# A change to a kernel

A Trainium2 kernel in Tile. Each change is traced through the code before it is run; then its result is given, and at the end why.

## The inputs

From the reference program:

~~~python
D_MODEL = 1024
BATCH = 1
SEQ = 512
DEPTH = 1
DEC_BATCH = 8
DEC_SEQ = 4
PAST_LEN = 4096
PAGE_SIZE = 128
CHUNK = 128
D_A = D_MODEL
GROUPS_A = 8
GW_A = D_A // GROUPS_A
HEAD_B = 64
D_B = D_MODEL
H_B = D_B // HEAD_B
DECAY_LORA = 64
ICLR_LORA = 64
GATE_LORA = 128
H_C = 4
D_C = D_MODEL
DH_C = D_C // H_C
N_MEM = 256
D_FF = 4 * D_MODEL
N_BRANCH = 3
P_SHIFT = 3 * D_B + DECAY_LORA + ICLR_LORA + GATE_LORA
P_IN = 2 * D_A + P_SHIFT + D_C + N_BRANCH * D_MODEL
RMS_EPS = 1e-6
LN_EPS = 1e-5
GN_EPS = 64e-5
kernel_name = "gmlp_rwkv7_memxattn_hybrid_step"
_first_inputs = setup_inputs
_narrow_inputs = setup_inputs
~~~

The reference program's inputs, by name, type and shape:

~~~text
x_prompt: float32 [1, 512, 1024]
x_sample: float32 [8, 4, 1024]
mem_prompt: float32 [1, 256, 1024]
cache_mem_k: float32 [1, 8, 256, 4, 256]
cache_mem_v: float32 [1, 8, 256, 4, 256]
state_shift: float32 [1, 8, 3328]
state_wkv: float32 [1, 8, 16, 64, 64]
norm1_g: float32 [1, 1024]
w_in: float32 [1, 1024, 9472]
shift_mu: float32 [1, 3328]
ln_v_g: float32 [1, 1024]
ln_v_b: float32 [1, 1024]
sg_w: float32 [1, 8, 128, 128]
sg_b: float32 [1, 8, 128]
w0: float32 [1, 1024]
w_w2: float32 [1, 64, 1024]
a0: float32 [1, 1024]
w_a2: float32 [1, 64, 1024]
w_g2: float32 [1, 128, 1024]
k_k: float32 [1, 1024]
k_a: float32 [1, 1024]
r_k: float32 [1, 16, 64]
lnx_g: float32 [1, 1024]
lnx_b: float32 [1, 1024]
mem_norm_g: float32 [1, 1024]
w_mem_k: float32 [1, 1024, 1024]
w_mem_v: float32 [1, 1024, 1024]
w_branch: float32 [1, 3, 1024, 1024]
w_out: float32 [1, 1024, 1024]
norm2_g: float32 [1, 1024]
w_up: float32 [1, 1024, 4096]
w_down: float32 [1, 4096, 1024]
norm_f_g: float32 [1024]
~~~

## The kernel

This version passes the check below. Parts that the changes do not touch are left out, as marked.

~~~python
import math
import re
from collections import deque
from contextlib import ExitStack
import concourse.bass as bass
import concourse.tile as tile
from concourse import mybir
from concourse.masks import make_identity
F32 = mybir.dt.float32
F32R = mybir.dt.float32r
AF = mybir.ActivationFunctionType
ALU = mybir.AluOpType
# ... lines 13 to 15 left out
T = 544
TP = 512
# ... lines 18 to 20 left out
CH = 32
NCH = TP // CH
# ... lines 23 to 44 left out
class Shape:
# ... lines 46 to 61 left out
    def unsqueeze(self, i):
        return self.view(self.shape[:i] + (1,) + self.shape[i:])
    def to_broadcast(self, shape):
        return self.view(shape)
    def rearrange(self, pattern, **sizes):
        left, right = (re.findall(r"\(([^)]*)\)|(\w+)", x) for x in pattern.split("->"))
        for (g, one), n in zip(left, self.shape):
            names = g.split() or [one]
            rest = [x for x in names if x not in sizes]
            for x in rest:
                sizes[x] = n // math.prod(sizes[y] for y in names if y not in rest)
        return self.view([math.prod(sizes[x] for x in (g.split() or [one])) for g, one in right])
class ShapePool(Dry):
    def tile(self, shape, dt, name=None, tag=None, bufs=None):
        return Shape(shape, dt)
# ... lines 77 to 113 left out
            t = self.tensor(name, out, aps, "tile_position" in k or aps[1].shape[0] == 64)
# ... lines 115 to 150 left out
class ModelContext(Dry):
    def tile_pool(self, name=None, bufs=1, space=None, **kwargs):
# ... lines 153 to 155 left out
        self.seq, self.picks, self.slots, self.lo = [], [], [], []
    def replay(self):
        self.picks, self.slots, self.lo = iter(self.picks), iter(self.slots), iter(self.lo)
# ... lines 159 to 235 left out
NOW, DONE = "now", "done"
def AFTER(t):
    return ("after", t)
def PAUSE(t):
    return ("pause", t)
# ... lines 241 to 243 left out
        self.ready, self.flag, self.done = 0.0, None, False
class Sched:
    def __init__(self, plan, model):
        self.plan, self.model = plan, model
        self.flags = set()
        self.times = {}
    def flag(self, name):
        self.flags.add(name)
        if self.model:
            self.times[name] = self.model.done
# ... lines 254 to 296 left out
def body(nc, tc, io, plan, dry, dbg=None):
# ... lines 298 to 300 left out
    sch = Sched(plan, nc.model if dry else None)
    V, S, G, PE = nc.vector, nc.scalar, nc.gpsimd, nc.tensor
    cp = ctx.enter_context(tc.tile_pool(name="const", bufs=1))
    wp_ = ctx.enter_context(tc.tile_pool(name="weights", bufs=2))
    ap_ = ctx.enter_context(tc.tile_pool(name="acts", bufs=1))
    dp = ctx.enter_context(tc.tile_pool(name="dram", bufs=1, space=bass.MemoryType.DRAM))
    def sb(pool, shape, name, dt=F32, tag=None, bufs=None):
        return pool.tile(list(shape), dt, name=name, tag=tag or name, **({} if bufs is None else dict(bufs=bufs)))
    pools = {}
    slots = []
# ... lines 311 to 327 left out
    def take():
        if dry:
            plan.slots.append([0])
            at = len(plan.slots) - 1
            while min(slots) > nc.model.free["pe"] + 0.01:
                plan.slots[at][0] += 1
                yield AFTER(max(0.05, min(slots) - nc.model.free["pe"]) if min(slots) < 1e9 else 0.2)
        else:
            for _ in range(next(plan.slots)[0]):
                yield NOW
        return pt()
    def pt_free(i):
        if dry:
# ... lines 341 to 346 stand in the diff
    src = {k: io[k] for k in ("memk", "memv", "win", "br", "wout", "up", "down")}
    W = Weights(nc, WPool(), src, plan, dry)
    vec = sb(cp, [128, NVEC], "vec")
    nc.sync.dma_start(vec, io["vec"])
    def vc(n, j):
        return vec[:, VEC[n] + j:VEC[n] + j + 1]
    ident = sb(cp, [128, 128], "ident")
    ones = sb(cp, [128, 128], "ones")
    bones = sb(cp, [128, 128], "bones")
    eps = sb(cp, [128, 4], "eps")
    omu = sb(cp, [128, 26], "omu")
    hv = sb(cp, [128, 40], "hv")
# ... lines 359 to 365 stand in the diff
    shs = sb(cp, [128, 26, 9], "shs")
    sst = sb(cp, [128, 26, 8], "sst")
    V.memset(ones, 1.0 / D)
    V.memset(eps[:, 0:1], RMS_EPS)
    V.memset(eps[:, 1:2], 1e-12)
    if not dry:
        make_identity(nc, ident)
    def affine(tl, pattern, op, base, mult):
        G.affine_select(out=tl, in_=tl, pattern=pattern, compare_op=op, fill=0.0, base=base, channel_multiplier=mult)
    def late_consts():
        nc.scalar.dma_start(sst, io["sst"])
# ... lines 377 to 380 left out
        V.tensor_scalar(omu, vec[:, VEC["mu"]:VEC["mu"] + 26], -1.0, 1.0, op0=ALU.mult, op1=ALU.add)
        V.tensor_scalar(hv[:, 0:8], vec[:, VEC["w0"]:VEC["w0"] + 8], 0.5, None, op0=ALU.mult)
        V.tensor_scalar(hv[:, 8:16], vec[:, VEC["a0"]:VEC["a0"] + 8], 0.5, None, op0=ALU.mult)
        V.tensor_scalar(hv[:, 16:24], vec[:, VEC["ka"]:VEC["ka"] + 8], 0.5, None, op0=ALU.mult)
        V.tensor_scalar(hv[:, 24:32], vec[:, VEC["ka"]:VEC["ka"] + 8], -1.0, 1.0, op0=ALU.mult, op1=ALU.add)
        V.tensor_scalar(hv[:, 32:40], vec[:, VEC["kk"]:VEC["kk"] + 8], 0.5, None, op0=ALU.mult)
        V.memset(smask, 1.0)
# ... lines 388 to 394 stand in the diff
            r = slice(32 * q, 32 * q + 32)
            affine(m4[r, 0:32], [[1, 32]], ALU.is_ge, 0, -1)
            affine(m4[r, 32:64], [[1, 32]], ALU.is_gt, 0, -1)
# ... lines 398 to 404 stand in the diff
                m4s[:, 32 * a:32 * a + 32].rearrange("p (b t) -> p b t", t=4),
                m4[:, 32 * a:32 * a + 32].rearrange("p (b t) -> p b t", t=4),
                bmask.unsqueeze(2).to_broadcast([128, 8, 4]), op=ALU.mult)
# ... lines 408 to 410 left out
    def flush():
        for p in list(pending):
            p[0].pop(0)()
            if not p[0]:
                pending.remove(p)
                if p[1] is not None:
                    pt_free(p[1])
    def trunk(key, xh, xl, evac, halves=HALVES, needs=None):
        ps, slot = yield from take()
        for kt in range(KT):
            if kt % 4 == 0:
                hi, lo = W.begin((*key, kt // 4))
            c = slice(kt % 4 * 128, kt % 4 * 128 + 128)
            for i, (w, x) in enumerate(((hi, xh), (hi, xl), (lo, xh))):
# ... lines 425 to 430 stand in the diff
                flush()
            if kt < KT - 1:
                yield NOW
        if needs and needs not in sch.flags:
            yield ("when", needs)
        late = evac(ps)
        if not isinstance(late, tuple):
            pt_free(slot)
        else:
            if late[1]:
                pt_free(slot)
            late, free = late
            pending.append((late if isinstance(late, list) else [late], None if free else slot))
        yield NOW
    jobs = [deque() for _ in range(3)]
    def trunk_stream():
        while True:
            job = next((q.popleft() for q in jobs if q and q[0][0]()), None)
            if job is None:
                flush()
                if "drain" in sch.flags and not any(jobs):
                    return
                yield AFTER(0.4)
# ... lines 454 to 458 left out
    def sum_bc(lhsT, rhs, ps=None):
        sl = None
# ... lines 461 to 464 left out
        if sl is not None:
            pt_free(sl)
# ... lines 467 to 505 left out
        G.tensor_tensor(sqm[k], memt[k], memt[k], op=ALU.mult)
        S.activation(mh[k], memt[k], AF.Copy, scale=vc("mg", k))
# ... lines 508 to 542 left out
    def norm1_stream():
# ... lines 544 to 550 left out
        for k in range(0, KT, 2):
            sq = acc[0] if k == 0 else sb(xp, [128, T], "n1sq0", bufs=2)
            S.activation(sq, xt[k], AF.Square)
            yield AFTER(N1_STEP) if k < 6 else DONE
            if k:
                V.tensor_tensor(acc[0], acc[0], sq, op=ALU.add)
        yield AFTER(N1_STEP)
        V.tensor_tensor(acc[0], acc[0], acc[1], op=ALU.add)
# ... lines 559 to 562 left out
        ps, sl = yield from take()
# ... lines 564 to 566 left out
        S.copy(recb, rec.unsqueeze(2).to_broadcast([128, 5, 128]))
# ... lines 568 to 570 left out
        S.copy(rs, ps[:, 256:800])
        pt_free(sl)
        yield DONE
        h = [None] * KT
        for k in range(KT + 2):
            if k > 1:
                G.tensor_tensor(hl[k - 2], h[k - 2], hh[k - 2], op=ALU.subtract)
            if 0 < k <= KT:
                S.copy(hh[k - 1], h[k - 1])
# ... lines 580 to 582 left out
            yield PAUSE(1.35)
# ... lines 584 to 586 left out
    psum(3)
    p2 = ExitStack()
    rp = p2.enter_context(tc.tile_pool(name="rwkv", bufs=1, reuse_waits="tile"))
# ... lines 590 to 607 stand in the diff
    G.memset(PP[:, :, 0:1], 1.0)
    G.memset(PQ[:, :, 0:1], 1.0)
    for i in range(2):
        for q in (0, 64):
            V.tensor_copy(CTs[i][q:q + 32, :, 0:32],
                          ident[q:q + 32, q:q + 32].unsqueeze(1).to_broadcast([32, 32, 32]))
            G.memset(CTs[i][q:q + 32, :, 32:64], 0.0)
    def shift(ps, j, t, after=None):
        mu = vc("mu", j)
        pss = ps[:, 768:800].rearrange("p (b t) -> p b t", t=4)
        S.activation(t, ps[:, 256:800], AF.Copy, scale=omu[:, j:j + 1])
        S.copy(shs[:, j, 0:1], ps[:, 767:768])
        S.copy(shs[:, j, 1:9], pss[:, :, 3])
        def late():
            V.scalar_tensor_tensor(t[:, 1:TP], ps[:, 256:767], mu, t[:, 1:TP], op0=ALU.mult, op1=ALU.add)
            ts = t[:, TP:T].rearrange("p (b t) -> p b t", t=4)
            V.scalar_tensor_tensor(ts[:, :, 1:4], pss[:, :, 0:3], mu, ts[:, :, 1:4], op0=ALU.mult, op1=ALU.add)
            V.scalar_tensor_tensor(ts[:, :, 0:1], sst[:, j, :].unsqueeze(2), mu, ts[:, :, 0:1],
# ... lines 626 to 632 left out
    def ev_la(ps):
        t = sb(rp, [128, 640], "t_x")[:, 0:T]
        def after():
            S.activation(la[0:64], t[0:64], AF.Tanh)
            V.tensor_copy(la[64:128], t[64:128])
            sch.flag("la")
        return shift(ps, 24, t, after)
    def ev_lg(ps):
        t = sb(rp, [128, T], "stg", bufs=STG)
        def after():
            S.activation(lg, t, AF.Tanh, scale=0.5)
            V.tensor_scalar(lg, lg, 0.5, 0.5, op0=ALU.mult, op1=ALU.add)
        return shift(ps, 25, t, after)
# ... lines 646 to 652 stand in the diff
    for pr in range(8):
# ... lines 654 to 660 stand in the diff
    def ev_h(dst, fn, kw, flags):
        def ev(ps):
            t = stage["h"]()
            S.activation(t, ps[:, 256:800], fn, **kw)
            nc.sync.dma_start(dst, t)
            for f in flags:
                sch.flag(f)
        return ev
    def ev_gelu(dst):
        def ev(ps):
# ... lines 671 to 673 left out
            def end():
                V.scalar_tensor_tensor(t, t, 1.0, x, op0=ALU.add, op1=ALU.mult)
                nc.sync.dma_start(dst, t)
            return [lambda: V.scalar_tensor_tensor(t, t, 1.0 / GELU_A, x, op0=ALU.add, op1=ALU.mult),
                    lambda: S.activation(t, t, AF.Tanh, scale=GELU_C * GELU_A), end], False
# ... lines 679 to 681 left out
    for i in range(48):
        j = i % 8
        flags = []
        if i < 8:
            col, dst, fn, kw = 42 + j, zq_d[j], AF.Copy, {}
        elif i < 16:
            col, dst, fn, kw = 8 + j, zv_d[j], AF.Copy, {}
        elif i < 24:
            col, dst, fn, kw = j, zu_d[j], AF.Copy, {}
        else:
            n, j = seq[i - 24]
            col, dst, fn, kw = 50 + n * 8 + j, gz_d[n * 8 + j], AF.Tanh, dict(scale=0.5)
            flags = [f"gz{n}{j}"] + (["hdone"] if i == 47 else [])
        put(1, always, ("win", col), ev_gelu(dst) if 8 <= i < 24 else ev_h(dst, fn, kw, flags))
    grp = {}
    wa2s = {}
    def load_wa2(pr):
        wa2s[pr] = sb(rp, [128, 128], "wa2", bufs=2)
        nc.sync.dma_start(wa2s[pr], io["wa2"][pr])
# ... lines 701 to 707 stand in the diff
        smp = sb(rp, [128, 3, 64], "smp")
        if pr == 0:
            yield ("need", "la")
        yield ("need", f"k{pr}")
        yield DONE
        k = rkv.pop(("k", pr))
# ... lines 714 to 717 left out
        ps, sl = yield from take()
        for o, s, n in HALVES:
            PE.matmul(ps[:, o:o + n], lhsT=wa2[0:64], rhs=la[0:64, s:s + n], start=True, stop=True)
        S.activation(sq, k, AF.Square, scale=vc("kk", pr))
        S.activation(L, ps[:, 256:800], AF.Tanh, scale=0.5, bias=hv[:, pr:pr + 1])
        pt_free(sl)
        yield DONE
        ps, sl = yield from take()
        for o, s, n in HALVES:
            PE.matmul(ps[:, o:o + n], lhsT=wa2[64:128], rhs=la[64:128, s:s + n], start=True, stop=True)
        S.activation(a, ps[:, 256:800], AF.Tanh, scale=0.5, bias=hv[:, 8 + pr:9 + pr])
        pt_free(sl)
        V.tensor_scalar(L, L, -DECAY_C, -DECAY_C, op0=ALU.mult, op1=ALU.add)
        S.activation(k1, k, AF.Copy, scale=hv[:, 24 + pr:25 + pr])
        yield DONE
        ps, sl = yield from take()
# ... lines 734 to 739 left out
        pt_free(sl)
        L2 = sb(rp, [128, T], "t_s")
        V.tensor_tensor_scan(L2, smask, L, 0.0, op0=ALU.mult, op1=ALU.add)
        yield DONE
        recb = sb(rp, [128, 640], "t_x")
        S.copy(recb.rearrange("p (a b) -> p a b", b=64), rec.unsqueeze(2).to_broadcast([128, 10, 64]))
        V.scalar_tensor_tensor(a, a, 1.0, k, op0=ALU.add, op1=ALU.mult)
        S.activation(PP[:, :, 1:33], L2[:, 0:TP].rearrange("p (c t) -> p c t", t=CH), AF.Exp)
        S.activation(PQ[:, :, 1:5], L2[:, TP:T].rearrange("p (c t) -> p c t", t=4), AF.Exp)
        yield DONE
        S.activation(L2, L2, AF.Exp, scale=-1.0)
        an = L
        ps, sl = yield from take()
        for b in range(5):
            w = 32 if b == 4 else 128
            PE.matmul(ps[:, 256 + 128 * b:256 + 128 * b + w],
                      lhsT=recb[:, 128 * b:128 * b + 128], rhs=ident[:, 128 - w:128], start=True, stop=True)
        yield DONE
        V.scalar_tensor_tensor(an, k, vc("kk", pr), ps[:, 256:800], op0=ALU.mult, op1=ALU.mult)
# ... lines 759 to 769 stand in the diff
        ac = a[:, 0:TP].rearrange("p (c t) -> p c t", t=CH)
        ic = L2[:, 0:TP].rearrange("p (c t) -> p c t", t=CH)
        rc = r[:, 0:TP].rearrange("p (c t) -> p c t", t=CH)
        nc_ = an[:, 0:TP].rearrange("p (c t) -> p c t", t=CH)
        G.tensor_tensor(BK[:, :, 0:32], kc, ic, op=ALU.mult)
        V.scalar_tensor_tensor(BK[:, :, 32:64], ac, hv[:, 32 + pr:33 + pr], ic, op0=ALU.mult, op1=ALU.mult)
        rk = sb(rp, [128, 640], "t_x")[:, 0:T]
        V.scalar_tensor_tensor(rk, r, vc("rk", pr), k, op0=ALU.mult, op1=ALU.mult)
        for A, rows in ((A2[0], slice(0, 64)), (A2[1], slice(64, 128))):
            yield DONE
            V.tensor_tensor(A[rows, pi, :, 0:32], rc[rows], PP[rows, :, 1:33], op=ALU.mult)
            V.scalar_tensor_tensor(A[rows, pi, :, 32:64], nc_[rows], -1.0, PP[rows, :, 0:32],
                                   op0=ALU.mult, op1=ALU.mult)
        yield ("need", f"v{pr}")
        v = rkv.pop(("v", pr))
        yield DONE
        ps, sl = yield from take()
        pb = sum_bc(bones, rk, ps)
# ... lines 788 to 795 stand in the diff
            for c in range(8 * c8, 8 * c8 + 8):
                o = (c % 8) * 64
                PE.matmul(ps[64:128, o:o + 64], lhsT=BK[0:64, c, :], rhs=A2[0][0:64, pi, c, :],
                          start=True, stop=True, tile_position=(0, 64))
                PE.matmul(ps[0:64, o:o + 64], lhsT=BK[64:128, c, :], rhs=A2[1][64:128, pi, c, :],
                          start=True, stop=True, tile_position=(64, 0))
            yield DONE
            p3 = ps[:, 0:512].rearrange("p (c t) -> p c t", t=64)
            cs = slice(8 * c8, 8 * c8 + 8)
# ... lines 805 to 811 stand in the diff
            V.tensor_tensor(A2[0][64:96, pi, cs, :], p3[64:96], m4[64:96].unsqueeze(1).to_broadcast([32, 8, 64]),
                            op=ALU.mult)
# ... lines 814 to 830 stand in the diff
            V.transpose(smp[64:96, 2, hf * 32:hf * 32 + 32], v[hf * 32:hf * 32 + 32, TP:T])
            V.transpose(smp[0:32, 2, hf * 32:hf * 32 + 32], v[64 + hf * 32:96 + hf * 32, TP:T])
        d["v"].append(v)
        d["BK"].append(BK)
# ... lines 835 to 866 stand in the diff
        for g in range(4):
            CT = CTs[g % 2]
            yield ("need", f"prep{2 * g + 1}")
# ... lines 870 to 873 left out
            V.transpose(X, CT[:, :, 32:64].rearrange("p m t -> p t m"))
            yield DONE
            for j in range(1, 31):
                n = 31 - j
                t3 = tmp[:, 0:n * j].rearrange("p (a b) -> p a b", b=j)
                G.tensor_tensor(t3, X[:, j + 1:32, j:j + 1].to_broadcast([128, n, j]),
                                X[:, j:j + 1, 0:j].to_broadcast([128, n, j]), op=ALU.mult)
# ... lines 881 to 883 left out
            V.tensor_copy(X.rearrange("p a b -> p (a b)")[:, 0:1024:33], qmask.to_broadcast([128, 32]))
# ... lines 885 to 887 left out
            V.transpose(CT[:, :, 32:64].rearrange("p m t -> p t m"), X)
            yield DONE
            for pi in range(2):
                ps, sl = yield from take()
                for c in range(NCH):
                    m = pi * NCH + c
                    for q in (32, 96):
                        PE.matmul(ps[q:q + 32, c * 32:c * 32 + 32], lhsT=Tt[q:q + 32, m, :],
                                  rhs=CT[q:q + 32, m, 0:32], start=True, stop=True, tile_position=(q, q))
                for q in (32, 96):
                    S.copy(CT[q:q + 32, pi * NCH:pi * NCH + NCH, 0:32],
                           ps[q:q + 32, 0:512].rearrange("p (c t) -> p c t", t=32))
                pt_free(sl)
# ... lines 901 to 980 stand in the diff
        G.tensor_tensor(Yt, Yt, mu[:, 0:n].unsqueeze(2).to_broadcast([128, n, 64]), op=ALU.subtract)
        yield DONE
        sqt = [sb(rp, [128, 8, 64], f"sqt{i}", tag=f"o{i // 8}") for i in range(0, n, 8)]
# ... lines 984 to 986 left out
        for i in range(0, n, 8):
            V.reduce_sum(va[:, i:i + 8], sqt[i // 8], axis=AX.X)
        V.tensor_scalar(va[:, 0:n], va[:, 0:n], 1.0 / 64.0, GN_EPS, op0=ALU.mult, op1=ALU.add)
        yield DONE
        G.tensor_tensor(va[:, 0:n], va[:, 0:n], mhalf[:, 0:n], op=ALU.pow)
# ... lines 992 to 1000 stand in the diff
                pr = 2 * g + pi
# ... lines 1002 to 1008 stand in the diff
                                YU[64 + 32 * pi:96 + 32 * pi, :, hf * 32:hf * 32 + 32])
# ... lines 1010 to 1015 stand in the diff
                G.tensor_tensor(y, y, vb[:, 0:TP], op=ALU.add)
                yield DONE
                ps, sl = yield from take()
                ps = sum_bc(wg, lg, ps)
                S.copy(gs[:, pr, :], ps[:, TP:T])
                yield DONE
                V.tensor_tensor(y, y, ps[:, 0:TP], op=ALU.mult)
                pt_free(sl)
                nc.sync.dma_start(yb_d[pr][:, 0:TP], y)
                yield AFTER(3.0)
            sch.flag(f"out{g}")
    def slot_512():
        ps, sl = yield from take()
# ... lines 1029 to 1038 stand in the diff
        Gs = sb(rp, [128, 8, 64], "Gs", tag="t_r", bufs=2)
        Ws = sb(rp, [128, 8, 64], "Ws", tag="t_k", bufs=2)
        Ys = sb(rp, [128, 8, 64], "Ys", tag="t_L")
        Ebd = sb(rp, [128, 8, 128], "Ebd", tag="Xinv")
# ... lines 1043 to 1046 left out
        yield AFTER(4.0)
        ps = (yield from slot_512())
        for pr in range(8):
            PE.matmul(ps[64:128, pr * 64:pr * 64 + 64], lhsT=BKs[0:64, pr, :], rhs=ARs[0:64, pr, :],
                      start=True, stop=True, tile_position=(0, 64))
            PE.matmul(ps[0:64, pr * 64:pr * 64 + 64], lhsT=BKs[64:128, pr, :], rhs=ARs[64:128, pr, :],
                      start=True, stop=True, tile_position=(64, 0))
        V.tensor_tensor(Gs, ps.rearrange("p (a b) -> p a b", b=64), m4s.unsqueeze(1).to_broadcast([128, 8, 64]),
                        op=ALU.mult)
        ps = (yield from slot_512())
        for pr in range(8):
            PE.matmul(ps[64:128, pr * 64:pr * 64 + 64], lhsT=BKs[0:64, pr, :], rhs=ident[0:64, 0:64],
                      start=True, stop=True, tile_position=(0, 64))
            PE.matmul(ps[0:64, pr * 64:pr * 64 + 64], lhsT=BKs[64:128, pr, :], rhs=ident[64:128, 64:128],
                      start=True, stop=True, tile_position=(64, 0))
        p3 = ps.rearrange("p (a b) -> p a b", b=64)
        S.copy(Ebd[0:64, :, 64:128], p3[0:64])
        S.copy(Ebd[64:128, :, 0:64], p3[64:128])
        yield DONE
        def state(pr, name):
            st = sb(rp, [128, 8, 64], name, tag=("t_n", "t_s")[pr % 2])
            nc.sync.dma_start(st.rearrange("p a b -> p (a b)"), io["swkv_in"][pr])
            return st
        def stack(pr):
            A = ARbd[pr % 2]
            V.tensor_copy(A[64:128, 0:64], ARs[64:128, pr, :])
            S.copy(A[0:64, 64:128], ARs[0:64, pr, :])
        sts = [state(0, "st"), state(1, "st")]
        stack(0)
        yield AFTER(2.0)
        for pr in range(8):
            ps, sl = yield from take()
# ... lines 1079 to 1085 left out
            V.tensor_tensor(tm, ps[:, 0:512].rearrange("p (a b) -> p a b", b=64),
                            bmask.unsqueeze(2).to_broadcast([128, 8, 64]), op=ALU.mult)
            pt_free(sl)
            V.reduce_sum(Ws[:, pr, :], tm.rearrange("p b d -> p d b"), axis=AX.X)
            yield DONE
        ps = (yield from slot_512())
        for pr in range(8):
            for q in (0, 64):
                PE.matmul(ps[q:q + 64, pr * 64:pr * 64 + 64], lhsT=Gs[q:q + 32, pr, :], rhs=Xs[q:q + 32, pr, :],
                          start=True, stop=True, tile_position=(q, q))
        V.tensor_tensor(Ws, Ws, ps.rearrange("p (a b) -> p a b", b=64), op=ALU.add)
        for q in (32, 96):
            V.tensor_copy(Xs[q:q + 32], Ws[q:q + 32])
        yield DONE
        for it in range(3):
            ps = (yield from slot_512())
            for pr in range(8):
                for q in (32, 96):
                    PE.matmul(ps[q:q + 32, pr * 64:pr * 64 + 64], lhsT=Gs[q:q + 32, pr, 32:64], rhs=Xs[q:q + 32, pr, :],
                              start=True, stop=True, tile_position=(q, q))
            for q in (32, 96):
                V.tensor_tensor(Xs[q:q + 32], Ws[q:q + 32], ps[q:q + 32].rearrange("p (a b) -> p a b", b=64), op=ALU.add)
            yield DONE
        ps = (yield from slot_512())
        for pr in range(8):
            for q in (32, 96):
                PE.matmul(ps[q - 32:q, pr * 64:pr * 64 + 64], lhsT=Gs[q:q + 32, pr, 0:32], rhs=Xs[q:q + 32, pr, :],
                          start=True, stop=True, tile_position=(q, q - 32))
        V.tensor_copy(Ys, Ws)
        for q in (0, 64):
            V.tensor_tensor(Ys[q:q + 32], Ws[q:q + 32], ps[q:q + 32].rearrange("p (a b) -> p a b", b=64), op=ALU.add)
        yield NOW
# ... lines 1118 to 1127 stand in the diff
        for pr in range(8):
            ps, sl = yield from take()
            PE.matmul(ps[:, 0:512], lhsT=Ebd[:, pr, :], rhs=uxs[pr].rearrange("p a b -> p (a b)"), start=True, stop=True)
            if pr + 1 < 8:
# ... lines 1132 to 1135 left out
            pt_free(sl)
            V.tensor_tensor(so, so, P4[:, pr, :].unsqueeze(2).to_broadcast([128, 8, 64]), op=ALU.mult)
            yield DONE
            nc.sync.dma_start(io["swkv"][pr], so.rearrange("p a b -> p (a b)"))
# ... lines 1140 to 1142 left out
        for hf in range(2):
            V.transpose(ysT[hf * 32:hf * 32 + 32], Ys[64:96, :, hf * 32:hf * 32 + 32])
            V.transpose(ysT[64 + hf * 32:96 + hf * 32], Ys[0:32, :, hf * 32:hf * 32 + 32])
        o = VEC["lxg"]
# ... lines 1147 to 1152 stand in the diff
        nc.sync.dma_start(yb_d[:, :, TP:T].rearrange("j p c -> p j c"), ysT)
        nc.sync.dma_start(io["shift"], shs.rearrange("p a b -> p (a b)"))
    trunk_run = Stream(trunk_stream(), back=True)
    sch.run(Stream(chain_stream()), Stream(inv_stream()), Stream(fill_stream()), Stream(prep_stream()),
# ... lines 1157 to 1159 left out
    p3 = ExitStack()
    fp = p3.enter_context(tc.tile_pool(name="tail", bufs=1, reuse_waits="tile"))
# ... lines 1162 to 1173 left out
    def load_gate(i):
        if i < 24 and i not in gtiles and "gz%d%d" % seq[i] in sch.flags:
            gtiles[i] = sb(fp, [128, T], "gt", bufs=3)
            nc.sync.dma_start(gtiles[i], gz_d[seq[i][0] * 8 + seq[i][1]])
    def put_proj(i):
        n, j = seq[i]
        def ev(ps):
            gt = gtiles.pop(i)
            if n == 1:
                acc[j] = sb(fp, [128, T], f"acc{j}")
            dst = acc[j] if n == 1 else gt
            V.scalar_tensor_tensor(dst, gt, 1.0, ps[:, 256:800], op0=ALU.add, op1=ALU.mult)
            if n != 1:
                G.tensor_tensor(acc[j], acc[j], gt, op=ALU.add)
            if i == 7:
                sch.flag("p1done")
            if n == 2:
                mhi[j], mlo[j] = pair(True, j, "m")
                def late():
                    S.activation(mhi[j], acc[j], AF.Copy, scale=0.5)
# ... lines 1194 to 1222 left out
    at = pq.enter_context(tc.tile_pool(name="att", bufs=1, reuse_waits="tile"))
# ... lines 1224 to 1344 left out
    def sample_att():
# ... lines 1346 to 1367 left out
        def products(first, ps):
            for i in range(first, first + 8):
                b = order[i][1]
                c = raw.pop(i)
                for k in range(2):
                    for h in range(4):
                        o = 256 * h + 28 * b
                        PE.matmul(ps[32 * h:32 * h + 32, 0:256], lhsT=qz[:, k, o:o + 32],
                                  rhs=c[:, h, k * 256:k * 256 + 256], start=b == 0 and k == 0, stop=b == 7 and k == 1,
                                  tile_position=(0, 32 * h))
                load(i + CACHEB)
                yield PAUSE(CACHE_US) if i % 8 < 7 else DONE
        ps = ps_s.tile([128, 512], F32, name="psa", tag="psa")
# ... lines 1381 to 1390 left out
        V.tensor_scalar(sc, sc, sm, None, op0=ALU.mult)
        yield DONE
        ps, sl = yield from take()
# ... lines 1394 to 1400 left out
        ps = ps_s.tile([128, 512], F32, name="psb", tag="psb")
# ... lines 1402 to 1405 left out
        ps, sl = yield from take()
        for dh in range(2):
            PE.transpose(ps[:, dh * 128:dh * 128 + 128], o[:, dh * 128:dh * 128 + 128], ident)
        of = sb(sa, [128, 8, TS], "of")
# ... lines 1410 to 1464 left out
            p = sb(at, [128, 4, 256], "pr")
# ... lines 1466 to 1515 left out
    fp2 = p3.enter_context(tc.tile_pool(name="mlp", bufs=1, reuse_waits="tile"))
# ... lines 1517 to 1589 left out
        ps, sl = [], []
# ... lines 1591 to 1595 left out
        for half, (o, s, n) in enumerate(HALVES):
# ... lines 1597 to 1644 left out
        ps, sl = yield from take()
# ... lines 1646 to 1660 left out
        ps = ps_n.tile([128, 512], F32, name=f"psn{half}", tag=f"psn{half}")
# ... lines 1662 to 1688 left out
    sch.flag("drain")
# ... lines 1690 to 1696 left out
def build(nc, tc, io, dbg=None):
# ... lines 1698 to 1765 left out
def kernel(**inputs):
# ... lines 1767 to 1770 left out
    io = {}
    for n, s in _IN.items():
        assert arrays[n].shape == s, n
        io[n] = nc.dram_tensor(n, s, F32, kind="ExternalInput").ap()
    for n, s in _OUT.items():
        io[n] = nc.dram_tensor(n, s, F32, kind="ExternalOutput").ap()
# ... lines 1777 to 1780 left out
~~~

## The check

Each version is built for the chip and then run in the instruction-level simulator with its race detector on. The run must end, and the outputs must be finite and agree with the reference within bounds. A version can fail by a data race, a semaphore race, a deadlock, NaN or inf, wrong values, a read of memory that it has not written, or a refusal by the build. The simulator fills memory that was never written with NaN and refuses most reads of bytes that still belong to an earlier tile. Tile gives a tile its slot at its first write; tiles of one tag take their slots in the order in which the code first writes them, while other ready work may be reordered; a deadlock over slots is found when the kernel is built.

## Change 1, to the kernel above

~~~diff
--- before.py
+++ after.py
@@ -341,6 +341,12 @@
             slots[i] = nc.model.done
     def pc():
         return pools["c"].tile([128, 512], F32, name="psc")
+    halves = []
+    def pc_half():
+        if not halves:
+            bank = pc()
+            halves.extend((bank[:, 0:256], bank[:, 256:512]))
+        return halves.pop(0)
     class WPool:
         def tile(self, shape, dt, name):
             return wp_.tile(shape, dt, name=name, tag=name, bufs={"wraw": RAWB, "whi": PARTB, "wlo": PARTB}[name])
@@ -359,7 +365,6 @@
     mhalf = sb(cp, [128, 16], "mhalf")
     smask = sb(cp, [128, T], "smask")
     m4 = sb(cp, [128, 64], "m4")
-    mct = sb(cp, [128, 64], "mct")
     m4s = sb(cp, [128, 64], "m4s")
     bmask = sb(cp, [128, 8], "bmask")
     qmask = sb(cp, [128, 1], "qmask")
@@ -388,7 +393,6 @@
         V.memset(smask[:, 0:TP].rearrange("p (c t) -> p c t", t=CH)[:, :, 0:1], 0.0)
         V.memset(smask[:, TP:T].rearrange("p (c t) -> p c t", t=4)[:, :, 0:1], 0.0)
         G.memset(m4, 1.0)
-        G.memset(mct, 0.0)
         G.memset(qmask, 0.0)
         G.memset(bmask, 1.0)
         for q in range(4):
@@ -398,7 +402,6 @@
             affine(bmask[r], [[-4, 8]], ALU.is_ge, 0, 1)
             affine(bmask[r], [[4, 8]], ALU.is_ge, 3, -1)
             if q % 2 == 1:
-                G.tensor_copy(mct[r], m4[r])
                 G.memset(qmask[r], 1.0)
         for a in range(2):
             G.tensor_tensor(
@@ -425,6 +428,8 @@
                 for o, s, n in halves:
                     PE.matmul(ps[:, o:o + n], lhsT=w[:, c], rhs=x[kt][:, s:s + n],
                               start=kt == 0 and i == 0, stop=kt == KT - 1 and i == 2)
+                if i < 2:
+                    yield NOW
             if kt % 4 in (0, 2):
                 W.advance(kt % 4 == 2)
             if kt in (1, 2, 3):
@@ -590,18 +595,16 @@
     la = sb(rp, [128, T], "la")
     lg = sb(rp, [128, T], "lg")
     AG = [[sb(rp, [128, 2, NCH, 64], f"AG{i}{q}") for q in "eo"] for i in range(2)]
-    Xe = sb(rp, [128, 2, NCH, 64], "Xe")
-    Xo = sb(rp, [128, 2, NCH, 64], "Xo")
-    Em = sb(rp, [128, 2, NCH, 64], "Em")
+    Xe = sb(rp, [128, 4, NCH // 2, 64], "Xe")
+    Xo = sb(rp, [128, 4, NCH // 2, 64], "Xo")
+    Em = sb(rp, [128, 4, NCH, 64], "Em")
     CTs = [sb(rp, [128, 2 * NCH, 64], f"CT{i}") for i in range(2)]
-    YUs = [sb(rp, [128, NCH, 64], f"YU{i}") for i in range(2)]
     PP = sb(rp, [128, NCH, 33], "PP")
     PQ = sb(rp, [128, NB, 5], "PQ")
     P4 = sb(rp, [128, 8, 8], "P4")
-    vbs = sb(rp, [128, 8, 32], "vbs")
     gs = sb(rp, [128, 8, 32], "gs")
     smp_d = dp.tile([8, 128, 192], F32, name="smp_d")
-    vb_d = dp.tile([8, 128, TP], F32, name="vb_d")
+    vb_d = dp.tile([8, 128, T], F32, name="vb_d")
     for i in range(2):
         G.memset(AG[i][1][32:64], 0.0)
     G.memset(Xo[32:64], 0.0)
@@ -646,7 +649,7 @@
     rkv = {}
     def ev_rkv(name, pr, j):
         def ev(ps):
-            t = rkv[name, pr] = sb(rp, [128, T], "t_" + name, bufs=3 if name == "v" else 2)
+            t = rkv[name, pr] = sb(rp, [128, T], "t_" + name, bufs=4 if name == "v" else 2)
             return shift(ps, j, t, lambda: sch.flag(f"{name}{pr}"))
         return ev
     put(0, always, ("win", SZ + 24), ev_la)
@@ -654,7 +657,7 @@
         for o, name in ((8, "k"), (0, "r"), (16, "v")):
             def cond(pr=pr, name=name):
                 return (pr < 2 or f"prep{pr - 2}" in sch.flags) and (
-                    name != "v" or pr < 3 or f"fill{(pr - 3) // 2}b" in sch.flags)
+                    name != "v" or pr < 4 or f"full{pr - 4}" in sch.flags)
             put(0, cond, ("win", SZ + o + pr), ev_rkv(name, pr, o + pr))
     put(1, always, ("win", SZ + 25), ev_lg)
     stage = {}
@@ -701,7 +704,7 @@
     def prep_pair(g, pi, d):
         pr = 2 * g + pi
         A2, CT = AG[g % 2], CTs[g % 2]
-        PC = d["PC"]
+        ip = pr % 4
         if pr < 7:
             load_wa2(pr + 1)
         wa2 = wa2s.pop(pr)
@@ -759,11 +762,16 @@
         pt_free(sl)
         V.scalar_tensor_tensor(k, a, hv[:, 16 + pr:17 + pr], k1, op0=ALU.mult, op1=ALU.add)
         yield ("need", f"r{pr}")
-        if g:
-            yield ("need", f"fill{g - 1}b")
+        if pr >= 2:
+            yield ("need", f"fill{pr - 2}")
+        if pr >= 4:
+            yield ("need", "chain0")
+        if ip == 0:
+            grp["PC"] = sb(rp, [128, 4, NCH], "PC")
+        PC = grp["PC"]
         r = rkv.pop(("r", pr))
         yield DONE
-        S.copy(PC[:, pi, :], PP[:, :, 32])
+        S.copy(PC[:, ip, :], PP[:, :, 32])
         S.copy(P4[:, pr, :], PQ[:, :, 4])
         BK = sb(rp, [128, NCH, 64], "BK", bufs=2)
         kc = k[:, 0:TP].rearrange("p (c t) -> p c t", t=CH)
@@ -788,8 +796,7 @@
         yield DONE
         vb = sb(rp, [128, T], "t_vb", tag="stg", bufs=STG)
         V.tensor_tensor(vb, v, pb, op=ALU.mult)
-        S.copy(vbs[:, pr, :], vb[:, TP:T])
-        nc.sync.dma_start(vb_d[pr], vb[:, 0:TP])
+        nc.sync.dma_start(vb_d[pr], vb)
         pt_free(sl)
         for c8 in range(2):
             ps, sl = yield from take()
@@ -805,7 +812,7 @@
             ms = slice(pi * NCH + 8 * c8, pi * NCH + 8 * c8 + 8)
             for q in (32, 96):
                 V.tensor_tensor(CT[q:q + 32, ms, :], p3[q:q + 32],
-                                mct[q:q + 32].unsqueeze(1).to_broadcast([32, 8, 64]), op=ALU.mult)
+                                m4[q:q + 32].unsqueeze(1).to_broadcast([32, 8, 64]), op=ALU.mult)
             yield DONE
             V.tensor_tensor(A2[1][0:32, pi, cs, :], p3[0:32], m4[0:32].unsqueeze(1).to_broadcast([32, 8, 64]),
                             op=ALU.mult)
@@ -814,17 +821,15 @@
             pt_free(sl)
             yield DONE
         sch.flag(f"g1_{pr}")
-        G.tensor_tensor(BK, BK, PC[:, pi, :].unsqueeze(2).to_broadcast([128, NCH, 64]), op=ALU.mult)
-        bs = sb(rp, [128, 64], "smpb")
-        V.tensor_tensor(bs[:, 0:32], k[:, TP:T], L2[:, TP:T], op=ALU.mult)
-        V.scalar_tensor_tensor(bs[:, 32:64], a[:, TP:T], hv[:, 32 + pr:33 + pr], L2[:, TP:T],
+        G.tensor_tensor(BK, BK, PC[:, ip, :].unsqueeze(2).to_broadcast([128, NCH, 64]), op=ALU.mult)
+        V.tensor_tensor(smp[:, 1, 0:32], k[:, TP:T], L2[:, TP:T], op=ALU.mult)
+        V.scalar_tensor_tensor(smp[:, 1, 32:64], a[:, TP:T], hv[:, 32 + pr:33 + pr], L2[:, TP:T],
                                op0=ALU.mult, op1=ALU.mult)
         V.tensor_tensor(smp[:, 0, 0:32].rearrange("p (c t) -> p c t", t=4),
                         r[:, TP:T].rearrange("p (c t) -> p c t", t=4), PQ[:, :, 1:5], op=ALU.mult)
         V.scalar_tensor_tensor(smp[:, 0, 32:64].rearrange("p (c t) -> p c t", t=4),
                                an[:, TP:T].rearrange("p (c t) -> p c t", t=4), -1.0, PQ[:, :, 0:4],
                                op0=ALU.mult, op1=ALU.mult)
-        S.copy(smp[:, 1, :], bs)
         for q in (32, 96):
             V.memset(smp[q:q + 32, 2, :], 0.0)
         for hf in range(2):
@@ -835,32 +840,30 @@
         sch.flag(f"prep{pr}")
         yield DONE
         nc.sync.dma_start(smp_d[pr], smp.rearrange("p a b -> p (a b)"))
-    def fill(g, half):
-        d = grp[g]
-        cs = slice(8 * half, 8 * half + 8)
-        tsl = slice(256 * half, 256 * half + 256)
-        for pi in range(2):
-            v = d["v"][pi]
-            BK = d["BK"][pi]
-            for n in range(2):
-                c4 = 8 * half + 4 * n
-                ps, sl = yield from take()
-                for c in range(c4, c4 + 4):
-                    PE.transpose(ps[0:64, (c - c4) * 128:(c - c4) * 128 + 128], BK[:, c, :], ident)
-                V.transpose(Xe[64:96, pi, cs, n * 32:n * 32 + 32],
-                            v[n * 32:n * 32 + 32, tsl].rearrange("p (c t) -> p c t", t=CH))
-                V.transpose(Xo[0:32, pi, cs, n * 32:n * 32 + 32],
-                            v[64 + n * 32:96 + n * 32, tsl].rearrange("p (c t) -> p c t", t=CH))
-                yield DONE
-                p3 = ps[0:64, 0:512].rearrange("p (c t) -> p c t", t=128)
-                S.copy(Em[0:64, pi, c4:c4 + 4, :], p3[:, :, 64:128])
-                V.tensor_copy(Em[64:128, pi, c4:c4 + 4, :], p3[:, :, 0:64])
-                pt_free(sl)
+    def values(i, v, k):
+        sl = slice(4 * k % 8, 4 * k % 8 + 4)
+        tsl = slice(128 * k, 128 * k + 128)
+        for n in range(2):
+            V.transpose(Xe[64:96, i, sl, n * 32:n * 32 + 32],
+                        v[n * 32:n * 32 + 32, tsl].rearrange("p (c t) -> p c t", t=CH))
+            V.transpose(Xo[0:32, i, sl, n * 32:n * 32 + 32],
+                        v[64 + n * 32:96 + n * 32, tsl].rearrange("p (c t) -> p c t", t=CH))
+    def fill(i, v, BK):
+        for c4 in range(0, NCH, 4):
+            ps, sl = yield from take()
+            for c in range(c4, c4 + 4):
+                PE.transpose(ps[0:64, (c - c4) * 128:(c - c4) * 128 + 128], BK[:, c, :], ident)
+            if c4 < 8:
+                values(i, v, c4 // 4)
+            yield DONE
+            p3 = ps[0:64, 0:512].rearrange("p (c t) -> p c t", t=128)
+            S.copy(Em[0:64, i, c4:c4 + 4, :], p3[:, :, 64:128])
+            V.tensor_copy(Em[64:128, i, c4:c4 + 4, :], p3[:, :, 0:64])
+            pt_free(sl)
     def prep_stream():
         load_wa2(0)
         for g in range(4):
             d = grp[g] = dict(v=[], BK=[])
-            d["PC"] = sb(rp, [128, 2, NCH], "PC", bufs=3)
             for pi in range(2):
                 yield from prep_pair(g, pi, d)
     def inv_stream():
@@ -901,80 +904,89 @@
                 yield DONE
             sch.flag(f"inv{g}")
     def fill_stream():
-        for g in range(4):
-            yield ("need", f"prep{2 * g + 1}")
-            if g:
-                yield ("need", f"chain{g - 1}h")
-            yield DONE
-            yield from fill(g, 0)
-            sch.flag(f"fill{g}a")
-            if g:
-                yield ("need", f"chain{g - 1}")
-            yield from fill(g, 1)
-            sch.flag(f"fill{g}b")
+        for pr in range(8):
+            i, d = pr % 4, grp.get(pr // 2)
+            yield ("need", f"prep{pr}")
+            if pr >= 4:
+                yield ("need", "chain0")
+            if pr >= 6:
+                yield ("need", f"read{pr - 6}")
+            yield DONE
+            d = grp[pr // 2]
+            yield from fill(i, d["v"][pr % 2], d["BK"][pr % 2])
+            sch.flag(f"fill{pr}")
+            if i == 3:
+                for k in (2, 3):
+                    yield ("need", f"chain{pr // 4}q{k}")
+                    for p in range(pr - 3, pr + 1):
+                        values(p % 4, grp[p // 2]["v"][p % 2], k)
+                        yield PAUSE(1.0)
+                        if k == 3:
+                            sch.flag(f"full{p}")
+                    sch.flag(f"fill{pr}q{k}")
     def chain_stream():
-        for g in range(4):
-            yield ("need", f"fill{g}a")
-            yield ("need", f"inv{g}")
-            d = grp[g]
-            PC = d["PC"]
-            Ae, Ao = AG[g % 2]
-            CT, YU = CTs[g % 2], YUs[g % 2]
-            if g >= 2:
-                yield ("need", f"out{g - 2}")
+        for h in range(2):
+            for p in range(4):
+                yield ("need", f"fill{4 * h + p}")
+            yield ("need", f"inv{2 * h}")
+            yield ("need", f"inv{2 * h + 1}")
+            PC = grp["PC"]
             G.memset(Xe[0:64, :, 0, :], 0.0)
             G.memset(Xo[64:128, :, 0, :], 0.0)
-            SF = sb(rp, [128, 2, 64], "SF")
             for c in range(NCH):
-                if c == NCH // 2:
-                    sch.flag(f"chain{g}h")
-                    yield ("need", f"fill{g}b")
-                ps = pc()
-                for pi in range(2):
-                    PE.matmul(ps[64:128, pi * 64:pi * 64 + 64], lhsT=Ae[0:96, pi, c, :], rhs=Xe[0:96, pi, c, :],
+                s, nx = c % 8, (c + 1) % 8
+                if c in (4, 8):
+                    sch.flag(f"chain{h}q{c // 4 + 1}")
+                if c in (8, 12):
+                    yield ("need", f"fill{4 * h + 3}q{c // 4}")
+                ps = pc_half()
+                for i in range(4):
+                    Ae, Ao = AG[i // 2]
+                    PE.matmul(ps[64:128, i * 64:i * 64 + 64], lhsT=Ae[0:96, i % 2, c, :], rhs=Xe[0:96, i, s, :],
                               start=True, stop=True, tile_position=(0, 64))
-                    PE.matmul(ps[0:64, pi * 64:pi * 64 + 64], lhsT=Ao[:, pi, c, :], rhs=Xo[:, pi, c, :],
+                    PE.matmul(ps[0:64, i * 64:i * 64 + 64], lhsT=Ao[:, i % 2, c, :], rhs=Xo[:, i, s, :],
                               start=True, stop=True, tile_position=(0, 0))
-                Wt = sb(rp, [128, 2, 64], "Wt", bufs=2)
-                S.copy(Wt, ps[:, 0:128].rearrange("p (a b) -> p a b", b=64))
+                Wt = sb(rp, [128, 4, 64], "Wt")
+                S.copy(Wt, ps.rearrange("p (a b) -> p a b", b=64))
                 if c:
-                    SP = sb(rp, [128, 2, 64], "SP", bufs=2)
+                    SP = sb(rp, [128, 4, 64], "SP")
                     for A, rows in ((Xe, slice(0, 64)), (Xo, slice(64, 128))):
-                        for pi in range(2):
-                            S.activation(SP[rows, pi, :], A[rows, pi, c, :], AF.Copy, scale=PC[rows, pi, c:c + 1])
+                        G.tensor_tensor(SP[rows], A[rows, :, s, :],
+                                        PC[rows, :, c:c + 1].to_broadcast([64, 4, 64]), op=ALU.mult)
                 yield DONE
-                ps = pc()
-                for pi in range(2):
-                    m = pi * NCH + c
+                ps = pc_half()
+                for i in range(4):
+                    m = i % 2 * NCH + c
                     for q in (0, 64):
-                        PE.matmul(ps[q:q + 64, pi * 64:pi * 64 + 64], lhsT=CT[q:q + 64, m, :], rhs=Wt[q:q + 64, pi, :],
-                                  start=True, stop=True, tile_position=(q, q))
-                p3 = ps[:, 0:128].rearrange("p (a b) -> p a b", b=64)
-                V.tensor_copy(Xo[32:64, :, c, :], p3[32:64])
-                V.tensor_copy(Xe[96:128, :, c, :], p3[96:128])
-                for pi in range(2):
+                        PE.matmul(ps[q:q + 64, i * 64:i * 64 + 64], lhsT=CTs[i // 2][q:q + 64, m, :],
+                                  rhs=Wt[q:q + 64, i, :], start=True, stop=True, tile_position=(q, q))
+                py = ps.rearrange("p (a b) -> p a b", b=64)
+                V.tensor_copy(Xo[32:64, :, s, :], py[32:64])
+                V.tensor_copy(Xe[96:128, :, s, :], py[96:128])
+                yield DONE
+                ps = pc_half()
+                for i in range(4):
+                    PE.matmul(ps[0:64, i * 64:i * 64 + 64], lhsT=Em[64:128, i, c, :], rhs=Xe[64:128, i, s, :],
+                              start=True, stop=True, tile_position=(64, 0))
+                    PE.matmul(ps[64:128, i * 64:i * 64 + 64], lhsT=Em[0:64, i, c, :], rhs=Xo[0:64, i, s, :],
+                              start=True, stop=True, tile_position=(0, 64))
+                p3 = ps.rearrange("p (a b) -> p a b", b=64)
+                for A, rows in ((Xe, slice(0, 64)), (Xo, slice(64, 128))):
+                    if c:
+                        V.tensor_tensor(A[rows, :, nx, :], p3[rows], SP[rows], op=ALU.add)
+                    else:
+                        V.tensor_copy(A[rows, :, nx, :], p3[rows])
+                yield DONE
+                for i in range(4):
                     for q in (0, 64):
-                        S.copy(YU[q + 32 * pi:q + 32 * pi + 32, c, :], p3[q:q + 32, pi, :])
-                yield DONE
-                ps = pc()
-                for pi in range(2):
-                    PE.matmul(ps[0:64, pi * 64:pi * 64 + 64], lhsT=Em[64:128, pi, c, :], rhs=Xe[64:128, pi, c, :],
-                              start=True, stop=True, tile_position=(64, 0))
-                    PE.matmul(ps[64:128, pi * 64:pi * 64 + 64], lhsT=Em[0:64, pi, c, :], rhs=Xo[0:64, pi, c, :],
-                              start=True, stop=True, tile_position=(0, 64))
-                p3 = ps[:, 0:128].rearrange("p (a b) -> p a b", b=64)
-                for A, rows in ((Xe, slice(0, 64)), (Xo, slice(64, 128))):
-                    dst = A[rows, :, c + 1, :] if c + 1 < NCH else SF[rows]
-                    if c:
-                        V.tensor_tensor(dst, p3[rows], SP[rows], op=ALU.add)
-                    else:
-                        V.tensor_copy(dst, p3[rows])
-                yield DONE
-            nc.sync.dma_start(io["pwkv"][2 * g:2 * g + 2].rearrange("a p v -> p a v"), SF)
-            sch.flag(f"chain{g}")
+                        r = q + 32 * (i % 2)
+                        S.copy(Em[r:r + 32, 2 + i // 2, c, :], py[q:q + 32, i, :])
+            for A, rows in ((Xe, slice(0, 64)), (Xo, slice(64, 128))):
+                nc.sync.dma_start(io["pwkv"][4 * h:4 * h + 4, rows].rearrange("a p v -> p a v"), A[rows, :, 0, :])
+            sch.flag(f"chain{h}")
     def group_norm(Yt, n):
-        mu = sb(rp, [128, 16], "gn_mu", bufs=2)
-        va = sb(rp, [128, 16], "gn_va", bufs=2)
+        mu = sb(rp, [128, 16], "gn_mu")
+        va = sb(rp, [128, 16], "gn_va")
         V.reduce_sum(mu[:, 0:n], Yt, axis=AX.X)
         V.tensor_scalar(mu[:, 0:n], mu[:, 0:n], 1.0 / 64.0, None, op0=ALU.mult)
         yield DONE
@@ -992,9 +1004,9 @@
         G.tensor_tensor(Yt, Yt, va[:, 0:n].unsqueeze(2).to_broadcast([128, n, 64]), op=ALU.mult)
     def out_stream():
         for g in range(4):
-            yield ("need", f"chain{g}")
-            yield DONE
-            YU = YUs[g % 2]
+            yield ("need", f"chain{g // 2}")
+            yield DONE
+            YU = Em[:, 2 + g % 2]
             yield from group_norm(YU, NCH)
             yield DONE
             for pi in range(2):
@@ -1002,7 +1014,7 @@
                 wg = sb(rp, [128, 128], "wg2")
                 nc.sync.dma_start(wg, io["wg2"][pr])
                 vb = sb(rp, [128, T], "vbr", tag="o0")
-                nc.sync.dma_start(vb[:, 0:TP], vb_d[pr])
+                nc.sync.dma_start(vb[:, 0:TP], vb_d[pr][:, 0:TP])
                 y = sb(rp, [128, T], "y_f", tag="o1")
                 for hf in range(2):
                     V.transpose(y[hf * 32:hf * 32 + 32, 0:TP].rearrange("p (c t) -> p c t", t=CH),
@@ -1010,6 +1022,8 @@
                     V.transpose(y[64 + hf * 32:96 + hf * 32, 0:TP].rearrange("p (c t) -> p c t", t=CH),
                                 YU[32 * pi:32 * pi + 32, :, hf * 32:hf * 32 + 32])
                     yield DONE
+                if pi == 1:
+                    sch.flag(f"read{g}")
                 y = y[:, 0:TP]
                 S.activation(y, y, AF.Identity, scale=vc("lxg", pr), bias=vc("lxb", pr))
                 yield DONE
@@ -1029,10 +1043,10 @@
         pt_free(sl)
         return ps[:, 0:512]
     def sample_stream():
-        yield ("need", "fill3b")
+        yield ("need", "fill7")
         yield ("need", "inv3")
         ABs = sb(rp, [128, 8, 128], "ABs", tag="BK", bufs=2)
-        Xs = sb(rp, [128, 8, 64], "Xs", tag="t_v", bufs=3)
+        Xs = sb(rp, [128, 8, 64], "Xs", tag="BK", bufs=2)
         nc.sync.dma_start(ABs, smp_d[:, :, 0:128].rearrange("a p c -> p a c"))
         nc.sync.dma_start(Xs, smp_d[:, :, 128:192].rearrange("a p c -> p a c"))
         ARs, BKs = ABs[:, :, 0:64], ABs[:, :, 64:128]
@@ -1118,10 +1132,11 @@
         for y in group_norm(Ys, 8):
             yield y
         def blocks(pr):
-            ux = sb(rp, [128, 8, 64], "ux", tag="t_v", bufs=3)
+            ux = sb(rp, [128, 8, 64], "ux", tag="t_v", bufs=4)
             G.tensor_tensor(ux, Xs[:, pr, :].unsqueeze(1).to_broadcast([128, 8, 64]),
                             bmask.unsqueeze(2).to_broadcast([128, 8, 64]), op=ALU.mult)
             return ux
+        yield ("need", "full7")
         sts = [state(0, "st2"), state(1, "st2")]
         uxs = [blocks(0)]
         yield AFTER(2.0)
@@ -1147,6 +1162,9 @@
         V.tensor_tensor(ysT, ysT, vec[:, o:o + 8].unsqueeze(2).to_broadcast([128, 8, 32]), op=ALU.mult)
         o = VEC["lxb"]
         V.tensor_tensor(ysT, ysT, vec[:, o:o + 8].unsqueeze(2).to_broadcast([128, 8, 32]), op=ALU.add)
+        vbs = sb(rp, [128, 8, 32], "vbs", tag="t_r", bufs=2)
+        nc.sync.dma_start(vbs, vb_d[:, :, TP:T].rearrange("j p c -> p j c"))
+        yield AFTER(2.0)
         V.tensor_tensor(ysT, ysT, vbs, op=ALU.add)
         yield ("need", "out3")
         V.tensor_tensor(ysT, ysT, gs, op=ALU.mult)
~~~

### Trace

1. The diff, in order.
- `pc_half` hands out columns 0:256 and 256:512 of one `psc` bank.
- `mct` goes; `m4` masks `CT`.
- `trunk` gains `yield NOW` between the three products.
- `Xe`, `Xo` become four pairs by eight chunk slots; `Em` becomes four pairs by 16; `YUs`, `vbs`, `SF` and `smpb` go; `vb_d` widens to T.
- `t_v` gets 4 buffers, with its condition on `full{pr-4}`.
- `prep_pair` waits on `fill{pr-2}` and `chain0`; `PC` is shared by four pairs with one buffer.
- `smp[:, 1]` is written directly.
- `fill`, `values`, `fill_stream`, `chain_stream` are rewritten; Y goes into `Em[:, 2:4]`.
- `gn_mu`, `gn_va` drop to one buffer.
- `out_stream` flags `read{g}`; `sample_stream` moves `Xs` to tag BK, waits on `full7`, and reloads `vbs` from DRAM.

2. Halves. Each chunk takes three. Chunk 0: bank0 low, bank0 high, bank1 low. Chunk 1: bank1 high, bank2 low, bank2 high. 16 chunks take 48, an even count, so no half is carried over. In chunk 1 `py` is bank2 low and is copied by Scalar after the third product wrote bank2 high. Is `py` still valid? `start=True` clears bits and not data (the Trainium skill, PSUM page), and each matmul is a complete group, so cleared bits harm nothing. Scalar reading `py` beside Vector reading `p3` touches one bank, but both are views of one tile, and the framework orders two engines on a bank of one tensor. Closed.

3. Do matmuls of different row tiles meet in one bank and quadrant? Inside a step, outputs 0:64 and 64:128 are different quadrants. Between steps, the second product needs `Wt` from the first, the third needs `Xe[96:128]` and `Xo[32:64]` from the second, and the next first needs the states from the third. Each step is complete before the next. Closed by those data dependencies.

4. Mask. `mct[r] = m4[r]` was set for odd q, rows 32:64 and 96:128, exactly the rows where `CT` is masked. Same values. The `trunk` yields fall inside an accumulation, but `ps` is its own slot and `hi, lo` are local; the stream runs one job at a time. Closed.

5. Ring. `values` with k=0,1,2,3 writes slots 0:4, 4:8, 0:4, 4:8 from columns 0, 128, 256, 384. k=2 needs `chain{h}q2`, flagged at c=4 after chunks 0 to 3 were emitted. c=8 flags q3, then needs `fill{4h+3}q2`; c=12 needs q3. The fill stream can satisfy each, because the flag precedes the need. Chunk 7 writes state slot 0, chunk 8 reads it; chunk 15 has nx=0, so slot 0 holds the final state that the DMA takes, [64,4,64] against four heads of `pwkv`. Rows 0:64 of `Xe` and 64:128 of `Xo` match the former `SF` rows. `Xo[32:64]` was memset and later holds finite u against zero rows of `Ao`. Closed.

6. Y in `Em`. The copy at chunk c targets `Em[r, 2 + i // 2, c]`, after the third product read pairs 2 and 3 of chunk c. Rows r are 0, 32, 64, 96, covering all 128. g=0 reads slot 2 with pairs 0 and 1, g=1 reads slot 3. The next fill of slot 2 (pr=6) needs `read0`, of slot 3 (pr=7) `read1`; both are flagged after the last transposes. Slots 0 and 1 need `chain0`. Closed.

7. Waits as a cycle? prep0..3 need only fill0, fill1; chain0 needs fill0..3, inv0, inv1. prep4 waits on chain0 holding no PSUM slot, since `pt_free(sl)` precedes it. v4 sits behind `full0`, set by k=3 values, which need chain q3, not prep4. fill6 needs read0, which needs only chain0 and `lg`. No cycle.

8. `AG[0]`, `CTs[0]` and the second `PC` are written by pair 4 after `chain0`. `PC` is taken by the chain after its fills, so h=1 gets the second tile. `PC[rows, :, c:c+1]` broadcasts [64,4,1] to [64,4,64], and GpSimd reads only SBUF. `SP` and `Wt` with one buffer: the last reader of chunk c is emitted before the first write of c+1. Closed.

9. `BK` has two buffers; pair pr takes one after `fill{pr-2}`. `ABs` and `Xs` take both after fill7, 4096 and 2048 bytes in 4096-byte slots. `ux` takes `t_v` after `full7`. `vbs` under `t_r` finds `Gs` or an old slot free. `vb_d` is a tracked DRAM tile; every `vb_d[pr]` is written in prep before the read of columns TP:T. Closed.

10. Space per partition in the rwkv pool: `Em` +8192, `YUs` -8192, `t_v` +2176, `vbs` -1024, `SF` -512, `smpb` -256, `PC` -128, group norm -128; `Wt` and `SP` are unchanged, `Xe`, `Xo` stay 8192. Total +128 there; const drops 256 with `mct`. Pools together do not grow.

11. `gn_mu` and `gn_va` with one buffer, used by `out_stream` and `sample_stream`, which can overlap after chain1. `mu` of the second waits for the first's GpSimd subtract, which needs nothing of the second: no cycle. `va` is filled from `sqt`, tag o0 (in `out_stream` o0 and o1). If one stream wrote `sqt` first and the other wrote `va` first, they would wait on each other. That needs an overtaking between the `sqt` write and the `reduce_sum`, a window of one or two yields; the recorded plan decides it, and lines 984 to 986 are left out. It stays possible, not shown.

12. `smp[:, 1]` written by Vector directly: same operands as `bs`, and the DMA to `smp_d` follows. Closed.

13. Forecast: no certain fault. The riskiest new access is Y written over `Em[:, 2:4]`, closed by the copy placed after the third product and by `read{pr - 6}`. The remaining doubt is the one-buffer group norm tags. A pass is expected.

Verdict before the run: it passes the check (chance of passing: 75 in 100).

### Result

The version passed the check.

## Why change 1 passed

A near version deadlocked:

~~~text
DeadlockException: Deadlock detected!
Tile Xs_8505 (needed by I-8507, InstDMACopy from kernel.py::1049) is waiting for a slot of tag 't_v' of pool 'rwkv' (bufs=4); all of that tag's slots are held by t_v_5148, t_v_5469, t_v_6476, t_v_7029.
If the tiles on a line above must be live at the same time, raise bufs= for their tag or give some of them another tag.
  line 1792, in kernel: with tile.TileContext(nc) as tc:
~~~

From that version to this one:

~~~diff
--- before.py
+++ after.py
@@ -429,4 +429,6 @@
                     PE.matmul(ps[:, o:o + n], lhsT=w[:, c], rhs=x[kt][:, s:s + n],
                               start=kt == 0 and i == 0, stop=kt == KT - 1 and i == 2)
+                if i < 2:
+                    yield NOW
             if kt % 4 in (0, 2):
                 W.advance(kt % 4 == 2)
@@ -703,5 +705,5 @@
         pr = 2 * g + pi
         A2, CT = AG[g % 2], CTs[g % 2]
-        PC, ip = d["PC"], 2 * (g % 2) + pi
+        ip = pr % 4
         if pr < 7:
             load_wa2(pr + 1)
@@ -765,4 +767,7 @@
         if pr >= 4:
             yield ("need", "chain0")
+        if ip == 0:
+            grp["PC"] = sb(rp, [128, 4, NCH], "PC")
+        PC = grp["PC"]
         r = rkv.pop(("r", pr))
         yield DONE
@@ -860,7 +865,4 @@
         for g in range(4):
             d = grp[g] = dict(v=[], BK=[])
-            if g % 2 == 0:
-                PC = sb(rp, [128, 4, NCH], "PC")
-            d["PC"] = PC
             for pi in range(2):
                 yield from prep_pair(g, pi, d)
@@ -929,5 +931,5 @@
             yield ("need", f"inv{2 * h}")
             yield ("need", f"inv{2 * h + 1}")
-            PC = grp[2 * h]["PC"]
+            PC = grp["PC"]
             G.memset(Xe[0:64, :, 0, :], 0.0)
             G.memset(Xo[64:128, :, 0, :], 0.0)
@@ -1045,5 +1047,5 @@
         yield ("need", "inv3")
         ABs = sb(rp, [128, 8, 128], "ABs", tag="BK", bufs=2)
-        Xs = sb(rp, [128, 8, 64], "Xs", tag="t_v", bufs=4)
+        Xs = sb(rp, [128, 8, 64], "Xs", tag="BK", bufs=2)
         nc.sync.dma_start(ABs, smp_d[:, :, 0:128].rearrange("a p c -> p a c"))
         nc.sync.dma_start(Xs, smp_d[:, :, 128:192].rearrange("a p c -> p a c"))
@@ -1135,4 +1137,5 @@
                             bmask.unsqueeze(2).to_broadcast([128, 8, 64]), op=ALU.mult)
             return ux
+        yield ("need", "full7")
         sts = [state(0, "st2"), state(1, "st2")]
         uxs = [blocks(0)]
~~~

The weakest place is where `sample_stream` borrows slots while `v` of pairs 4 to 7 is still in use. `values` reads each `v` again for k=2 and for k=3, behind `("need", f"chain{pr // 4}q{k}")`, so each lives until `full{p}`.

The near version gave `Xs` tag `t_v` with `bufs=4` after only `fill7` and `inv3`. Its message says the DMA writing `Xs` waits while `t_v_5148`, `t_v_5469`, `t_v_6476` and `t_v_7029` hold every slot. Likely these are the `v` tiles of pairs 4 to 7, whose last reads the code writes after that DMA. The message gives only the slot side; the returning edge, likely queue order behind sample work that needs `Xs`, is not printed.

Here `Xs` has tag `BK`. Every `BK` tile is last read by the transposes in `fill`, before `fill7` is flagged, so the two slots serve `ABs` and `Xs`. `ux` still uses `t_v`, but now follows `yield ("need", "full7")`, flagged after the last `values`. The deciding rule, that a slot frees only after its tile's last accessor, comes from Tile; the message shows only that all four slots are held. The other differences, the added yields and where `PC` is taken, are not named by the message.

On a chip. No chip run of this version is shown, and a pass in the simulator leaves that open.

The trace in hindsight. The forecast was right. Step 9 decided it: `BK` for `Xs` after `fill7`, `ux` after `full7`, though it never asked what holding `t_v` earlier would do.

Step 7 is false in "prep0..3 need only fill0, fill1": `prep_pair` also needs `la` and `k{pr}`, `r{pr}`, `v{pr}`. None of these waits on `chain0` for pairs 0 to 3, so the absence of a cycle there stands. The same step's "chain0 needs fill0..3, inv0, inv1" leaves out `fill3q2` and `fill3q3`, which the chain needs at c=8 and c=12; step 5 shows that the flags `chain0q2` and `chain0q3` come before those needs, so no cycle follows.

Recounted: 3 × 16 = 48 halves; the rwkv pool changes by 8192 - 8192 + 2176 - 1024 - 512 - 256 - 128 - 128 = +128 bytes, const by -256.

Step 11 rested partly on left-out lines and the recorded plan; the passed build settles that no slot cycle arose from `gn_mu` and `gn_va`.

To carry over. When a late stream borrows a tag whose tiles gain later reads and all of whose slots may be held, check that some holder's last read is written before the borrower's first write, as by a flag set after that read, or that this read waits for nothing behind that write.
